# A change to a kernel

A Trainium2 kernel in raw Bass. Each change is traced through the code before it is run; then its result is given, and at the end why.

## The inputs

From the reference program:

~~~python
D_MODEL = 1024
BATCH = 1
SEQ = 1024
DEPTH = 1
DEC_BATCH = 8
DEC_SEQ = 8
PAST_LEN = 4096
PAGE_SIZE = 128
ATT_HEADS = 8
N_KV_HEADS = 2
HEAD_DIM = 64
ATT_WIDTH = ATT_HEADS * HEAD_DIM
ROPE_THETA = 500000.0
IDX_HEADS = 8
IDX_DIM = 64
TOPK_MAX = 256
Q_BLOCK = 128
GDN_HEADS = 4
GDN_DK = 128
GDN_DV = 128
GDN_WIDTH = GDN_HEADS * GDN_DV
GDN_CONV_DIM = 2 * GDN_HEADS * GDN_DK + GDN_WIDTH
CONV_K = 4
GDN_CHUNK = 64
MIX_WIDTH = ATT_WIDTH + GDN_WIDTH
D_FF = 2816
LN_EPS = 1e-5
NORM_EPS = 1e-6
DEEP_ALPHA = (2 * DEPTH) ** 0.25
DEEP_BETA = (8 * DEPTH) ** -0.25
SPLITS = (ATT_WIDTH, N_KV_HEADS * HEAD_DIM, N_KV_HEADS * HEAD_DIM, IDX_HEADS * IDX_DIM, IDX_DIM, IDX_HEADS,
          GDN_CONV_DIM, GDN_WIDTH, GDN_HEADS, GDN_HEADS)
IN_WIDTH = sum(SPLITS)
SPLIT_POINTS = tuple(int(s) for s in np.cumsum(SPLITS)[:-1])
kernel_name = 'dsa_gdn_macaron_deepnorm_step'
~~~

The reference program's inputs, by name, type and shape:

~~~text
x_prompt: float32 [1, 1024, 1024]
x_sample: float32 [8, 8, 1024]
cache_k: float32 [1, 320, 128, 2, 64]
cache_v: float32 [1, 320, 128, 2, 64]
cache_kidx: float32 [1, 320, 128, 64]
state_gdn: float32 [1, 8, 4, 128, 128]
state_conv: float32 [1, 8, 3, 1536]
page_table: int32 [8, 32]
ffn1_w_gate: float32 [1, 1024, 2816]
ffn1_w_up: float32 [1, 1024, 2816]
ffn1_w_down: float32 [1, 2816, 1024]
ln1_g: float32 [1, 1024]
ln1_b: float32 [1, 1024]
w_in: float32 [1, 1024, 3408]
conv_w: float32 [1, 4, 1536]
a_log: float32 [1, 4]
dt_bias: float32 [1, 4]
gdn_norm_w: float32 [1, 128]
w_o: float32 [1, 1024, 1024]
ln2_g: float32 [1, 1024]
ln2_b: float32 [1, 1024]
ffn2_w_gate: float32 [1, 1024, 2816]
ffn2_w_up: float32 [1, 1024, 2816]
ffn2_w_down: float32 [1, 2816, 1024]
ln3_g: float32 [1, 1024]
ln3_b: float32 [1, 1024]
~~~

## The kernel

This version passes the check below. Parts that the changes do not touch are left out, as marked.

~~~python
from contextlib import ExitStack
import numpy as np
import concourse.bass as bass
from concourse import mybir
F32 = mybir.dt.float32
F32R = mybir.dt.float32r
BF16 = mybir.dt.bfloat16
I32 = mybir.dt.int32
ALU = mybir.AluOpType
ACT = mybir.ActivationFunctionType
AX = mybir.AxisListType
P = 128
D = 1024
KT = D // P
PROMPT = 1024
DEC_B, DEC_T = 8, 8
SAMPLE = DEC_B * DEC_T
NT = PROMPT + SAMPLE
SLICES = 3
SL = 364
USED = (SL, SL, NT - 2 * SL)
TP = SLICES * SL
TILES = 9
D_FF = 2816
FB = D_FF // P
CHUNKS = FB // 2
ALPHA = 2.0 ** 0.25
LN_EPS = 1e-5
NORM_EPS = 1e-6
def tile_width(t):
    return P if t < PROMPT // P else SAMPLE
def slices(t):
    return [slice(s * SL, (s + 1) * SL) for s in range(t)]
class Scope:
    def __init__(self, nc, ctx, name, side="left"):
        self.nc, self.ctx, self.name, self.side = nc, ctx, name, side
    def sb(self, name, shape, dt=F32):
        return self.ctx.enter_context(self.nc.sbuf_tensor(f"{self.name}_{name}", shape, dt, side=self.side))
    def ps(self, name, shape, dt=F32):
        return self.ctx.enter_context(self.nc.psum_tensor(f"{self.name}_{name}", shape, dt))
    def sem(self, name):
        return self.nc.alloc_semaphore(f"{self.name}_{name}")
class Named(dict):
    def __init__(self, sc):
        super().__init__()
        self.sc = sc
    def __missing__(self, name):
        self[name] = self.sc.sem(name)
        return self[name]
def three_pass(pe, out, w_hi, w_lo, x_hi, x_lo, ks, start=True, stop=True):
    last = None
# ... lines 52 to 57 left out
def load_tokens(nc, x_prompt, x_sample, ident, res, x_hi, x_lo, raws, w_gate, w_up):
    with ExitStack() as ctx:
        sc = Scope(nc, ctx, "load")
        rows = sc.sb("rows", [P, 2, D])
        turned = sc.ps("turned", [P, 2, KT, P])
        rows_in = [sc.sem("rows_in0"), sc.sem("rows_in1")]
        turned_done, hi_done, lo_done, res_done, pads = (sc.sem(n) for n in (
            "turned_done", "hi_done", "lo_done", "res_done", "pads"))
        block = ctx.enter_context(nc.Block())
        @block.sync
        def _(sp):
            for t in range(TILES):
                w = tile_width(t)
                src = x_prompt[0, t * P:(t + 1) * P, :] if t < TILES - 1 else x_sample.rearrange("b t d -> (b t) d")
                if t >= 2:
                    sp.wait_ge(turned_done, t - 1)
                sp.dma_start(rows[0:w, t % 2, :], src).then_inc(rows_in[t % 2], 16)
        @block.gpsimd
        def _(pool):
            load_first(pool, raws, w_gate, w_up, sc.sem("first_in"))
        @block.tensor
        def _(pe):
            for t in range(TILES):
                w = tile_width(t)
                pe.wait_ge(rows_in[t % 2], 16 * (t // 2 + 1))
# ... lines 83 to 88 left out
                last.then_inc(turned_done, 1)
        @block.scalar
        def _(act):
            for t in range(TILES):
                w, c = tile_width(t), t * P
                act.wait_ge(turned_done, t + 1)
                act.activation(x_hi[:, :, c:c + w], turned[:, t % 2, :, 0:w], ACT.Copy).then_inc(hi_done, 1)
        @block.vector
        def _(dve):
            for buf in (x_hi, x_lo, res):
                dve.memset(buf[:, :, NT:TP].bitcast(F32) if buf is not res else buf[:, :, NT:TP], 0.0)
            for t in range(TILES):
                w, c = tile_width(t), t * P
                dve.wait_ge(hi_done, t + 1)
                dve.tensor_scalar(res[:, :, c:c + w], turned[:, t % 2, :, 0:w], ALPHA, None,
                                  ALU.mult).then_inc(res_done, 1)
                dve.tensor_tensor(x_lo[:, :, c:c + w], turned[:, t % 2, :, 0:w],
                                  x_hi[:, :, c:c + w].bitcast(F32), ALU.subtract).then_inc(lo_done, 1)
def first_weights(sc, name):
    return {k: sc.sb(f"{name}_raw_{k}", [P, 1024]) for k in "gu"}
def load_first(eng, raws, w_gate, w_up, sem):
    for kind, w in (("g", w_gate), ("u", w_up)):
# ... lines 111 to 119 stand in the diff
        lo = {k: sc.sb(f"lo_{k}", [P, 1024], F32R) for k in "gu"}
        d_hi = sc.sb("hi_d", [P, 2, 1024], F32R)
        d_lo = sc.sb("lo_d", [P, 2, 1024], F32R)
        act_buf = sc.sb("hidden", [P, 2, TP])
        h_hi = sc.sb("h_hi", [P, 2, 2, TP], F32R)
# ... lines 125 to 130 stand in the diff
        gate_filled, up_filled, down_filled = (sc.sem(n) for n in ("gate_filled", "up_filled", "down_filled"))
        silu_done, mul_done, hhi_done, hlo_done, added_a, added_b = (sc.sem(n) for n in (
            "silu_done", "mul_done", "hhi_done", "hlo_done", "added_a", "added_b"))
        filled = {"g": gate_filled, "u": up_filled}
        block = ctx.enter_context(nc.Block())
        def weight_block(w, n):
            return w[0, :, bass.ts(n, P)].rearrange("(k p) f -> p k f", p=P)
        def load(eng, kind, n, first):
            if not first:
                eng.wait_ge(wlo_done[kind], n)
            if kind == "d":
                src = w_down[0, bass.ts(n, P), :]
                dst = raw["d"][:, :]
            else:
                src = weight_block(w_gate if kind == "g" else w_up, n)
                dst = raw[kind][:, :].rearrange("p (k f) -> p k f", k=KT)
            eng.dma_start(dst, src).then_inc(raw_in[kind], 16)
        @block.sync
        def _(sp):
            with sp.Fori(1, FB) as n:
                load(sp, "g", n, False)
                load(sp, "u", n, False)
# ... lines 153 to 158 stand in the diff
            with pool.Fori(1, FB - 2) as n:
                load(pool, "d", n, False)
        @block.tensor
        def _(pe):
            def gates(g, par, first=False):
                for fb in range(2):
                    n = g * 2 + fb
                    pe.wait_ge(wlo_done["g"], n + 1)
                    if fb == 1 or not first:
                        pe.wait_ge(silu_done, n)
                    if fb == 0 and not first:
                        pe.wait_ge(added_a, g * 4 - 4)
                    three_pass(pe, ps_a, lambda k: hi["g"][:, k * P:(k + 1) * P],
                               lambda k: lo["g"][:, k * P:(k + 1) * P],
                               lambda k: x_hi[:, k], lambda k: x_lo[:, k], range(KT)).then_inc(gate_filled, 1)
                    pe.wait_ge(wlo_done["u"], n + 1)
                    if fb == 1 or not first:
                        pe.wait_ge(mul_done, n)
                    if fb == 0 and not first:
                        pe.wait_ge(added_b, g * 4 - 4)
# ... lines 179 to 184 stand in the diff
                    pe.wait_ge(wlo_done["u"], FB + 1)
                else:
                    pe.wait_ge(wlo_done["d"], d * 2 + 2)
                pe.wait_ge(hlo_done, d * 2 + 2)
                if last:
                    pe.wait_ge(added_a, d * 4)
                    pe.wait_ge(added_b, d * 4)
                for m in range(8):
# ... lines 193 to 196 left out
                    else:
                        pe.wait_ge(added_a if m % 2 == 0 else added_b, d * 4 + m // 2)
# ... lines 199 to 204 left out
            gates(0, 0, first=True)
            with pe.Fori(0, CHUNKS // 2) as i:
                gates(i * 2 + 1, 1)
                down(i * 2, 0)
# ... lines 209 to 216 stand in the diff
                gates(i * 2 + 2, 0, False, False)
                down(i * 2 + 1, False)
            gates(CHUNKS - 2, 1, False, False)
            down(CHUNKS - 3, False)
            gates(CHUNKS - 1, 0, False, True)
            down(CHUNKS - 2, False, True)
            down(CHUNKS - 1, True)
        @block.scalar
        def _(act):
            def weight_hi(kind, n, first=False):
                if not first:
                    act.wait_ge(raw_in[kind], n * 16)
                    act.wait_ge(filled[kind], n)
# ... lines 230 to 239 stand in the diff
                    act.wait_ge(gate_filled, n + 1)
                    if not first:
                        act.wait_ge(hlo_done, n - 1)
                    act.activation(act_buf[:, fb, :].rearrange("p (s c) -> p s c", s=SLICES), ps_a[:, :, 0:SL],
                                   ACT.Silu).then_inc(silu_done, 1)
                    if not (last and fb == 1):
                        weight_hi("g", n + 1)
                    act.wait_ge(mul_done, n + 1)
                    if not first:
                        act.wait_ge(down_filled, g * 8 - 8)
                    act.activation(h_hi[:, par, fb, :], act_buf[:, fb, :], ACT.Copy).then_inc(hhi_done, 1)
                    if not (last and fb == 1):
# ... lines 252 to 281 stand in the diff
                    if not (last and fb == 1):
                        weight_lo("g", n + 1)
                    dve.wait_ge(silu_done, n + 1)
                    dve.wait_ge(up_filled, n + 1)
                    hid = act_buf[:, fb, :].rearrange("p (s c) -> p s c", s=SLICES)
                    dve.tensor_tensor(hid, hid, ps_b[:, :, 0:SL], ALU.mult).then_inc(mul_done, 1)
                    dve.wait_ge(hhi_done, n + 1)
                    dve.tensor_tensor(h_lo[:, par, fb, :], act_buf[:, fb, :], h_hi[:, par, fb, :].bitcast(F32),
# ... lines 290 to 316 stand in the diff
def norm(nc, name, g, b, ident, ones_mean, res, x_hi, x_lo, resid_out=None, early=None, store=None):
    with ExitStack() as ctx:
        sc = Scope(nc, ctx, name)
        gb = sc.sb("gb", [P, 2, KT])
        sq = sc.sb("sq", [P, 2, KT, SL])
        eps = sc.sb("eps", [P, 1])
        table = sc.sb("table", [P, 1])
        rstd = sc.sb("rstd", [P, SLICES, SL])
        mean = sc.ps("mean", [P, SLICES, 512])
        var = sc.ps("var", [P, 2, 512])
        if store is not None:
            turned = sc.ps("turned", [P, 3, 4, P])
            rows = sc.sb("rows", [P, 3, D])
        s = Named(sc)
        block = ctx.enter_context(nc.Block())
        cols = slices(SLICES)
        last_slice = [((t + 1) * P - 1 if t < TILES - 1 else NT - 1) // SL for t in range(TILES)]
        @block.sync
        def _(sp):
            column_load(sp, gb[:, 0, :], g[0], s["gb_in"])
            column_load(sp, gb[:, 1, :], b[0], s["gb_in"])
            if resid_out is not None:
                for i in range(SLICES):
                    for h in range(2):
                        sp.wait_ge(s["made"], KT * i + 4 * h + 4)
                        sp.dma_start(resid_out[4 * h:4 * h + 4, :, cols[i]].rearrange("k p c -> p k c"),
                                     res[:, 4 * h:4 * h + 4, cols[i]]).then_inc(s["res_out"], 16)
                sp.wait_ge(s["res_out"], 32 * SLICES)
            if early is not None:
                early(sp, s["early_in"])
            if store is not None:
                y_prompt, y_sample = store
                for t in range(TILES):
                    w = tile_width(t)
                    dst = (y_prompt[0, t * P:(t + 1) * P, :] if t < TILES - 1
                           else y_sample.rearrange("b t d -> (b t) d"))
                    sp.wait_ge(s["copied"], 2 * t + 2)
                    sp.dma_start(dst, rows[0:w, t % 3, :]).then_inc(s[f"out_done{t % 3}"], 16)
# ... lines 355 to 357 left out
        def _(pe):
# ... lines 359 to 363 left out
            def variances(i):
                pe.wait_ge(s["squared"], i + 1)
                if i >= 2:
                    pe.wait_ge(s["std_done"], i - 1)
                for k in range(KT):
                    last = pe.matmul(var[:, i % 2, 0:SL], ones_mean[:, :], sq[:, i % 2, k, :],
                                     start=k == 0, stop=k == KT - 1)
                last.then_inc(s["var_done"], 1)
# ... lines 372 to 395 left out
        def _(act):
# ... lines 397 to 405 left out
            def shift(i, h):
                act.wait_ge(s["squared"], i + 1)
                act.wait_ge(s["scaled"], 2 * i + h + 1)
                for k in range(4 * h, 4 * h + 4):
                    act.activation(res[:, k, cols[i]], res[:, k, cols[i]], ACT.Identity, scale=gb[:, 0, k:k + 1],
                                   bias=gb[:, 1, k:k + 1]).then_inc(s["made"], 1)
                if x_hi is not None:
                    act.wait_ge(s["made"], KT * i + 4 * h + 4)
                    act.activation(x_hi[:, 4 * h:4 * h + 4, cols[i]], res[:, 4 * h:4 * h + 4, cols[i]], ACT.Copy
                                   ).then_inc(s["hi_done"], 1)
# ... lines 416 to 431 left out
        def _(dve):
            def centre(i):
                dve.wait_ge(s["mean_done"], i + 1)
                dve.tensor_tensor(res[:, :, cols[i]], res[:, :, cols[i]],
                                  mean[:, i, 0:SL].unsqueeze(1).to_broadcast([P, KT, SL]),
                                  ALU.subtract).then_inc(s["centred"], 1)
            def invert(i):
                dve.wait_ge(s["std_done"], i + 1)
                dve.reciprocal(rstd[:, i, :], rstd[:, i, :]).then_inc(s["inverted"], 1)
            def scale(i):
                dve.wait_ge(s["inverted"], i + 1)
                dve.wait_ge(s["squared"], i + 1)
                dve.wait_ge(s["centred"], i + 1)
                for h in range(2):
                    r = res[:, 4 * h:4 * h + 4, cols[i]]
                    dve.tensor_tensor(r, r, rstd[:, i, :].unsqueeze(1).to_broadcast([P, 4, SL]), ALU.mult
                                      ).then_inc(s["scaled"], 1)
            def low(i, h):
                if x_hi is not None:
                    dve.wait_ge(s["hi_done"], 2 * i + h + 1)
                    dve.wait_ge(s["made"], KT * i + 4 * h + 4)
                    x = slice(4 * h, 4 * h + 4)
                    dve.tensor_tensor(x_lo[:, x, cols[i]], res[:, x, cols[i]], x_hi[:, x, cols[i]].bitcast(F32),
                                      ALU.subtract)
            def copy(i):
                for t in range(TILES):
# ... lines 458 to 460 left out
                    for half in range(2):
                        n = 2 * t + half
                        dve.wait_ge(s["turned_done"], n + 1)
                        if t >= 3:
                            dve.wait_ge(s[f"out_done{t % 3}"], 16 * (t // 3))
                        dve.tensor_copy(rows[0:w, t % 3, half * 512:half * 512 + 512].rearrange(
                            "p (k f) -> p k f", k=4), turned[0:w, n % 3, :, :]).then_inc(s["copied"], 1)
            dve.memset(eps[:, :], LN_EPS).then_inc(s["eps_set"], 1)
# ... lines 469 to 476 left out
            scale(1)
            copy(0)
            low(1, 0)
            invert(2)
            scale(2)
            low(1, 1)
            copy(1)
# ... lines 484 to 489 stand in the diff
CONV_K = 4
QKV_BLOCKS = 12
W_Q, W_K, W_V, W_QI, W_KI, W_WI, W_QKV, W_Z, W_BA = 0, 512, 640, 768, 1280, 1344, 1352, 2888, 3400
ROT = HD // 4
# ... lines 494 to 502 left out
def rope_tables():
    half = ROT // 2
# ... lines 505 to 513 left out
def index_work():
# ... lines 515 to 517 left out
    for c, pair in enumerate(pairs):
        for h in range(0, 8, 2):
            for part, head in ((0, h), (1, h + 1), (0, h + 1), (1, h)):
                t, lo, hi = pair[part]
                work.append((2 * c + part, t, head, lo, hi))
    return work
INDEX_FROM, INDEX_TO = 7, 12
SEARCH_BITS = {14: 2, 15: 2, 16: 1, 17: 2, 18: 2, 19: 2, 20: 4, 21: 1, 22: 2, 23: 2, 24: 3, 25: 3, 26: 3, 27: 3}
def spare_slots(n, k):
# ... lines 527 to 532 left out
    if INDEX_FROM <= n < INDEX_TO:
        first = (n - INDEX_FROM) * 16 + 2 * k
# ... lines 535 to 542 left out
def project(nc, w_in, cos_in, sin_in, causal_in, conv_w, state_conv, a_log, dt_bias, ident, ones, x_hi, x_lo,
# ... lines 544 to 548 left out
    before = {}
# ... lines 550 to 553 left out
    with ExitStack() as ctx:
        sc = Scope(nc, ctx, "proj")
        raw = sc.sb("raw", [P, 2, 1024])
# ... lines 557 to 575 left out
        ps = [sc.ps("ps_a", [P, SLICES, 512]), sc.ps("ps_b", [P, SLICES, 512])]
# ... lines 577 to 582 left out
        rows = shared[0:27, TILES * P + TP:TILES * P + TP + QKV_BLOCKS * P]
# ... lines 584 to 587 left out
        block = ctx.enter_context(nc.Block())
        arrived, total, vec_blocks = [], [0, 0], [0]
        for n, (kind, _, parts) in enumerate(plan):
# ... lines 591 to 838 left out
            def weight_lo(n):
                dve.wait_ge(s["whi_done"], n + 1)
                if plan[n][0] == "wba":
                    v = lambda b: b[:, n % 2, :].rearrange("p (k f) -> p k f", k=KT)[:, :, 0:16]
                    dve.tensor_tensor(v(w_lo), v(raw), v(w_hi).bitcast(F32), ALU.subtract).then_inc(s["wlo_done"], 1)
                else:
                    dve.tensor_tensor(w_lo[:, n % 2, :], raw[:, n % 2, :], w_hi[:, n % 2, :].bitcast(F32),
                                      ALU.subtract).then_inc(s["wlo_done"], 1)
# ... lines 847 to 1012 left out
        sc = Scope(nc, ctx, "delta")
        cur = sc.sb("cur", [P, 2, 12, P])
        q_n, m, x, tt, gu, x1, o = (sc.sb(n, [P, 2, GH, P]) for n in ("q_n", "m", "x", "tt", "gu", "x1", "o"))
# ... lines 1016 to 1025 left out
        block = ctx.enter_context(nc.Block())
        @block.sync
        def _(sp):
            for c in range(n_chunks):
                if c >= 2:
                    sp.wait_ge(s["turned"], c - 1)
                sp.dma_start(cur[:, c % 2], qkv_in[:, :, c * P:(c + 1) * P]).then_inc(s[f"staged{c % 2}"], 16)
            sp.wait_ge(s["state_done"], n_chunks)
            sp.dma_start(state_out, state[:, :, :]).then_inc(s["state_stored"], 16)
            sp.wait_ge(s["state_stored"], 16)
        @block.gpsimd
        def _(pool):
            def store(c):
                pool.wait_ge(s["o_done"], c + 1)
                pool.dma_start(o_out[c], o[:, c % 2].rearrange("p h v -> p (h v)")).then_inc(s[f"o_stored{c % 2}"], 16)
            for c in range(n_chunks):
                store(c)
            for g in range(2):
                pool.wait_ge(s[f"o_stored{g}"], 16 * pairs)
# ... lines 1045 to 1393 left out
    cols = slice(PROMPT, NT)
    upper, strict, causal_t, levels = masks
    with ExitStack() as ctx:
        sc = Scope(nc, ctx, "sdelta")
# ... lines 1398 to 1405 left out
        gu, x1, m, pt, x, y, tt = (sc.sb(i, [n, GH, n]) for i in ("gu", "x1", "m", "pt", "x", "y", "tt"))
# ... lines 1407 to 1419 left out
        block = ctx.enter_context(nc.Block())
        state_rows = state[:, :, :, :].rearrange("p b h v -> p (b h) v")
        @block.sync
        def _(sp):
            sp.dma_start(cur[:, :, :], qkv_in[:, :, cols]).then_inc(s["staged"], 16)
            sp.dma_start(state_rows, state_in.rearrange("b h k v -> k (b h) v")).then_inc(s["state_loaded"], 16)
            sp.wait_ge(s["o_done"], 1)
            sp.dma_start(o_out, o[:, :, :].rearrange("p h v -> p (h v)")).then_inc(s["stored"], 16)
            for h in range(GH):
                sp.wait_ge(s["state_added"], h + 1)
                sp.dma_start(state_out[:, h].rearrange("b k v -> k b v"), state[:, :, h, :]).then_inc(s["stored"], 16)
            sp.wait_ge(s["stored"], 16 * (GH + 1))
        @block.gpsimd
        def _(pool):
            for dst, src in later_tables:
                pool.dma_start(dst, src).then_inc(s["later_in"], 16)
# ... lines 1436 to 1554 left out
                dve.tensor_tensor(dst[:, :, :], src[0:n], over_cols(scale, P), ALU.mult).then_inc(s["scaled"], 1)
# ... lines 1556 to 1608 left out
PAGES = 32
# ... lines 1610 to 1630 left out
    _, numbers = nc.values_load_multi_w_load_instructions(pages[0:1, slot:slot + 4], engines=(engine,))
# ... lines 1632 to 1635 left out
    pairs, chunks, bufs = DEC_B // 2, PAGES // 4, 8
# ... lines 1637 to 1642 left out
        sc = Scope(nc, ctx, "ixs")
        raw = sc.sb("raw", [P, bufs, 4, P])
# ... lines 1645 to 1654 left out
        turned = sc.ps("turned", [P, 2, 512])
        dots = sc.ps("dots", [P, 2, 512])
        total = sc.ps("total", [P, 2, 512])
# ... lines 1658 to 1661 left out
        block = ctx.enter_context(nc.Block())
# ... lines 1663 to 1671 left out
        def _(sp):
            for n in range(total_steps):
                load_step(sp, mybir.EngineType.SP, "sp", n)
        @block.gpsimd
        def _(pool):
            for n in range(total_steps):
                load_step(pool, mybir.EngineType.Pool, "pool", n)
# ... lines 1679 to 1805 left out
    cols = []
    for _, w, total, eng in items:
        a = eng == "act"
        cols.append([w - TOPK + 1, 2 * TOPK - 1 - w, 2 if a else 1, -total if a else 0])
    table = np.broadcast_to(np.array(cols, np.float32).T[None], (P, 4, len(cols)))
# ... lines 1811 to 1820 left out
        self.table, self.bits = sc.sb(f"{name}_table", [P, 4, n]), sc.sb(f"{name}_bits", [P, TOP_BITS + n], I32)
        self.found, self.cand, self.hit, self.low, self.high = (
            sc.sb(f"{name}_{i}", [P, n], I32) for i in ("found", "cand", "hit", "low", "high"))
# ... lines 1824 to 1826 left out
        t, w, _, _ = self.items[i]
# ... lines 1828 to 1875 left out
        found, low, high, hit = (x[:, :] for x in (self.found, self.low, self.high, self.hit))
# ... lines 1877 to 1916 left out
        self.parts = sc.sb(f"{name}_parts", [P, 2 * ACT_PARTS])
# ... lines 1918 to 1951 left out
    for k, (n, a, _) in enumerate(slots):
# ... lines 1953 to 1958 left out
        sc = Scope(nc, ctx, "att")
        probs = sc.sb("probs", [P, 2, 2, PROMPT])
        probs_t = sc.sb("probs_t", [P, 2, 2, 8, P])
        peak, low = sc.sb("peak", [P, 4]), sc.sb("low", [P, 4])
# ... lines 1963 to 1971 left out
        turned = sc.ps("turned", [P, 2, 4, P])
# ... lines 1973 to 1975 left out
        block = ctx.enter_context(nc.Block())
# ... lines 1977 to 1979 left out
        def _(sp):
            for i, t in enumerate(order + [TILES - 1]):
                cols = slice(t * P, t * P + tile_width(t))
                sp.dma_start(q[:, :, cols], q_in[:, :, cols].rearrange("j p c -> p j c")).then_inc(s[f"q_in{i}"], 16)
            sp.wait_ge(s[f"q_in{TILES - 1}"], 16)
# ... lines 1985 to 2212 left out
    pairs, chunks, bufs, lag = DEC_B // 2, PAGES // 4, 4, 10
    total = pairs * chunks
    owner = {0: ("sp", "sp", "act", "sp"), 1: ("act", "pool", "pool", "pool")}
    with ExitStack() as ctx:
        sc = Scope(nc, ctx, "ats")
# ... lines 2218 to 2228 left out
        low = sc.sb("low", [P, 2])
        sums = sc.sb("sums", [P, 2, chunks + 1])
        norm = sc.sb("norm", [P, 2])
        out = sc.sb("out", [P, 2, HD])
        turned = sc.ps("turned", [P, 2, 512])
# ... lines 2234 to 2239 left out
        block = ctx.enter_context(nc.Block())
# ... lines 2241 to 2276 left out
        def _(sp):
            for j in range(4):
                sp.dma_start(q[:, j, :], q_in[j, :, PROMPT:NT]).then_inc(s["q_in"], 16)
            load_all(sp, mybir.EngineType.SP, "sp")
        @block.gpsimd
        def _(pool):
            load_all(pool, mybir.EngineType.Pool, "pool")
# ... lines 2284 to 2509 left out
def mixer_output(nc, w_o, res_in, mix_hi, mix_lo, res):
    with ExitStack() as ctx:
        sc = Scope(nc, ctx, "wo")
        raw = sc.sb("raw", [P, 2, 1024])
        w_hi = sc.sb("w_hi", [P, 2, 1024], F32R)
        w_lo = sc.sb("w_lo", [P, 2, 1024], F32R)
        ps = [sc.ps("ps_a", [P, SLICES, 512]), sc.ps("ps_b", [P, SLICES, 512])]
        s = Named(sc)
        block = ctx.enter_context(nc.Block())
# ... lines 2519 to 2531 left out
        def _(pool):
            for par in range(2):
                pool.wait_ge(s[f"raw_in{par}"], 48)
            for m in range(KT):
                pool.dma_start(res[:, m, :], res_in[m]).then_inc(s["res_in"], 16)
# ... lines 2537 to 2566 left out
        def _(dve):
# ... lines 2568 to 2572 left out
            def low(m):
                dve.wait_ge(s["hi_made"], m + 1)
                dve.tensor_tensor(w_lo[:, m % 2, :], raw[:, m % 2, :], w_hi[:, m % 2, :].bitcast(F32),
                                  ALU.subtract).then_inc(s["lo_made"], 1)
# ... lines 2577 to 2605 left out
def load_constants(nc, name, pairs, casts=(), zeros=()):
    with ExitStack() as ctx:
        sc = Scope(nc, ctx, name)
        s = Named(sc)
        block = ctx.enter_context(nc.Block())
        @block.sync
        def _(sp):
            for dst, src in pairs:
                sp.dma_start(dst, src).then_inc(s["in"], 16)
            sp.wait_ge(s["in"], 16 * len(pairs))
        @block.vector
        def _(dve):
            for buf in zeros:
                dve.memset(buf[:, :, :], 0.0)
            dve.wait_ge(s["in"], 16 * len(pairs))
            for dst, src in casts:
                dve.tensor_copy(dst, src)
def decoder_step(nc, a, t, out):
# ... lines 2624 to 2626 left out
    res_d = dram("scratch_res", [KT, P, TP])
# ... lines 2628 to 2630 left out
    with ExitStack() as ctx:
        sc = Scope(nc, ctx, "main")
        ident, ones, ones_mean = (sc.sb(n, [P, P]) for n in ("ident", "ones", "ones_mean"))
        with nc.cleanup_on_exit():
            load_constants(nc, "tables", [(ident[:, :], t["ident"]), (ones[:, :], t["ones"]),
                                          (ones_mean[:, :], t["ones_mean"])])
        with ExitStack() as keep:
            with ExitStack() as c1:
                m = Scope(nc, c1, "first")
                x_hi = m.sb("x_hi", [P, KT, TP], F32R)
                x_lo = m.sb("x_lo", [P, KT, TP], F32R)
# ... lines 2642 to 2655 stand in the diff
                wi_tok = r.sb("wi_tok", [P, TILES, 8])
                beta, gate = r.sb("beta", [P, TILES, GH]), r.sb("gate", [P, TILES, GH])
                unit = r.sb("unit", [P, TILES, 8])
                qi_s = r.sb("qi_s", [P, 4, SAMPLE])
# ... lines 2660 to 2673 left out
            with ExitStack() as c2:
# ... lines 2675 to 2679 left out
                squares = b.sb("squares", [P, TILES, GH])
                with ExitStack() as c3:
                    bias_p = Scope(nc, c3, "cut", side="right").sb("bias_p", [P, sum(WIDTHS)], BF16)
                    scores_s = Scope(nc, c3, "index", side="right").sb("scores_s", [P, WIDE])
# ... lines 2684 to 2725 left out
                    with nc.cleanup_on_exit():
                        attend_prompt(nc, ident[:, :], ident_bf[:, :], later_bf[:, :], q, k_t, v_tok, top_s,
                                      bias_p, bias_s, mix_hi, mix_lo, a["gdn_norm_w"], q_d, z_d, o_d, squares)
                with nc.cleanup_on_exit():
                    attend_sample(nc, ident[:, :], a["cache_k"].rearrange("l n p k d -> l n p (k d)"),
                                  a["cache_v"].rearrange("l n p k d -> l n p (k d)"), q_d, k_t, v_tok, sel_bf, pages,
                                  bias_s, mix_hi, mix_lo)
# ... lines 2733 to 2738 stand in the diff
                norm(nc, "ln2", a["ln2_g"], a["ln2_b"], ident, ones_mean, res, mix_hi, mix_lo,
# ... lines 2740 to 2749 stand in the diff
_OUTS = {"y_prompt": (1, 1024, 1024), "y_sample": (8, 8, 1024), "k_prompt": (1, 1, 1024, 2, 64),
         "v_prompt": (1, 1, 1024, 2, 64), "kidx_prompt": (1, 1, 1024, 64), "gdn_prompt": (1, 1, 4, 128, 128),
         "conv_prompt": (1, 1, 3, 1536), "k_sample": (1, 8, 8, 2, 64), "v_sample": (1, 8, 8, 2, 64),
# ... lines 2753 to 2766 left out
~~~

## The check

Each version is built for the chip and then run in the instruction-level simulator with its race detector on. The run must end, and the outputs must be finite and agree with the reference within bounds. A version can fail by a data race, a semaphore race, a deadlock, NaN or inf, wrong values, a read of memory that it has not written, or a refusal by the build. The simulator fills memory that was never written with NaN and refuses most reads of bytes that still belong to an earlier tile. The race detector takes semaphore waits and drains, with what follows from them, as order. Queue order serves between TensorE's matmuls and transposes, except in the row-tile case below; on another engine it does not order a compute instruction's write after an earlier compute instruction's read, whatever the distance. It also counts as data races, when nothing orders them, two engines on one PSUM bank and 32-partition quadrant, reads included; two matmuls from different row tiles of one tiling mode into one bank and quadrant; and two Pool instructions in which different Q7 cores both read or both write the same 16 partitions, the cores being counted from each operand's start partition. A wait on an engine's compute instruction covers its earlier compute instructions. Most reads of SBUF or PSUM bytes last written under another tensor's name are refused, padding included.

## Change 1, to the kernel above

~~~diff
--- before.py
+++ after.py
@@ -111,9 +111,14 @@
         eng.dma_start(raws[kind][:, :].rearrange("p (k f) -> p k f", k=KT),
                       w[0, :, 0:P].rearrange("(k p) f -> p k f", p=P)).then_inc(sem, 16)
     eng.wait_ge(sem, 32)
-def ffn(nc, name, w_gate, w_up, w_down, res, x_hi, x_lo, raws, weigh=False):
+def ffn(nc, name, w_gate, w_up, w_down, res, x_hi, x_lo, raws, ident, ones_mean, rstd_tok, rstd=None, weigh=False,
+        rows_in=()):
     with ExitStack() as ctx:
         sc = Scope(nc, ctx, name)
+        total = sc.sb("total", [P, TP])
+        row_mean = sc.sb("row_mean", [P, 2])
+        eps, table = sc.sb("eps", [P, 1]), sc.sb("table", [P, 1])
+        var = sc.sb("var", [P, TILES])
         raw = dict(raws, d=sc.sb("raw_d", [P, 1024]))
         res_scaled, pads_set = sc.sem("res_scaled"), sc.sem("pads_set")
         hi = {k: sc.sb(f"hi_{k}", [P, 1024], F32R) for k in "gu"}
@@ -125,6 +130,9 @@
         h_lo = sc.sb("h_lo", [P, 2, 2, TP], F32R)
         ps_a = sc.ps("ps_a", [P, SLICES, 512])
         ps_b = sc.ps("ps_b", [P, SLICES, 512])
+        stat = sc.ps("stat", [P, 2, 512])
+        cols = slices(SLICES)
+        s = Named(sc)
         raw_in = {k: sc.sem(f"raw_in_{k}") for k in "gud"}
         whi_done = {k: sc.sem(f"whi_done_{k}") for k in "gud"}
         wlo_done = {k: sc.sem(f"wlo_done_{k}") for k in "gud"}
@@ -153,6 +161,10 @@
             for k, kind in enumerate("gu"):
                 sp.wait_ge(wlo_done[kind], FB)
                 sp.dma_start(raw[kind][:, :], w_down[0, bass.ts(FB - 2 + k, P), :]).then_inc(raw_in[kind], 16)
+            for dst, src in rows_in:
+                sp.dma_start(dst, src).then_inc(s["rows_in"], 16)
+            if rows_in:
+                sp.wait_ge(s["rows_in"], 16 * len(rows_in))
         @block.gpsimd
         def _(pool):
             load(pool, "d", 0, True)
@@ -179,6 +191,37 @@
                     three_pass(pe, ps_b, lambda k: hi["u"][:, k * P:(k + 1) * P],
                                lambda k: lo["u"][:, k * P:(k + 1) * P],
                                lambda k: x_hi[:, k], lambda k: x_lo[:, k], range(KT)).then_inc(up_filled, 1)
+                    if first:
+                        residual_means((0, 1) if fb == 0 else (2,))
+            def residual_means(parts):
+                for i in parts:
+                    if i == 0:
+                        pe.wait_ge(s["residual_summed"], KT - 1)
+                    if i == 2:
+                        pe.wait_ge(s["centred"], 1)
+                    pe.matmul(stat[:, i % 2, 0:SL], ones_mean[:, :], total[:, cols[i]], start=True, stop=True
+                              ).then_inc(s["mean_done"], 1)
+            def variances():
+                for part, squares in enumerate((total, act_buf[:, 1])):
+                    if part == 0:
+                        pe.wait_ge(s["stat_cleared"], 1)
+                        pe.wait_ge(s["squares_summed"], KT - 2)
+                    else:
+                        pe.wait_ge(s["squared"], KT)
+                    for t in range(TILES):
+                        w = tile_width(t)
+                        last = pe.matmul(stat[0:w, 1, part * TILES + t:part * TILES + t + 1],
+                                         squares[:, t * P:t * P + w], ones_mean[:, 0:1], start=True, stop=True)
+                    last.then_inc(s["var_done"], 1)
+                if rstd is None:
+                    return
+                pe.wait_ge(s["inverted"], 1)
+                flat = ps_a[:, :, :].rearrange("p s c -> p (s c)")
+                for t in range(TILES):
+                    w = tile_width(t)
+                    last = pe.transpose(flat[:, t * P:t * P + w], rstd_tok[0:w, t:t + 1].to_broadcast([w, P]),
+                                        ident[0:w, 0:w])
+                last.then_inc(s["spread"], 1)
             def down(d, par, last=False):
                 if last:
                     pe.wait_ge(wlo_done["g"], FB + 1)
@@ -209,8 +252,11 @@
                 gates(i * 2 + 2, 0)
                 down(i * 2 + 1, 1)
             down(CHUNKS - 1, 0, last=True)
-        def per_chunk(eng, gates, down):
+            pe.wait_ge(added_a, CHUNKS * 4)
+            variances()
+        def per_chunk(eng, gates, down, begin):
             gates(0, 0, True, False)
+            begin()
             with eng.Fori(0, CHUNKS // 2 - 1) as i:
                 gates(i * 2 + 1, 1, False, False)
                 down(i * 2, False)
@@ -230,10 +276,11 @@
                 act.activation(hi[kind][:, :], raw[kind][:, :], ACT.Copy).then_inc(whi_done[kind], 1)
             def down_hi(d, first=False):
                 for k in range(2):
-                    act.wait_ge(raw_in["d"], (d * 2 + k + 1) * 16)
+                    act.wait_ge(s["row_mean_made"], d * 2 + k + 1)
                     if not first:
                         act.wait_ge(down_filled, d * 8)
-                    act.activation(d_hi[:, k, :], raw["d"][:, :], ACT.Copy).then_inc(whi_done["d"], 1)
+                    act.activation(d_hi[:, k, :], raw["d"][:, :], ACT.Identity, bias=row_mean[:, k:k + 1]
+                                   ).then_inc(whi_done["d"], 1)
             def gates(g, par, first, last):
                 for fb in range(2):
                     n = g * 2 + fb
@@ -252,30 +299,82 @@
                         weight_hi("u", n + 1)
             weight_hi("g", 0, first=True)
             weight_hi("u", 0, first=True)
-            down_hi(0, first=True)
             if weigh:
                 for k in range(KT):
                     act.activation(res[:, k, :], res[:, k, :], ACT.Copy, scale=ALPHA).then_inc(res_scaled, 1)
             def down(d, last, one_left=False):
                 if one_left:
-                    for kind in "gu":
-                        act.wait_ge(raw_in[kind], FB * 16)
+                    for k, kind in enumerate("gu"):
+                        act.wait_ge(s["row_mean_made"], d * 2 + k + 3)
                         act.wait_ge(filled[kind], FB)
-                        act.activation(hi[kind][:, :], raw[kind][:, :], ACT.Copy).then_inc(whi_done[kind], 1)
+                        act.activation(hi[kind][:, :], raw[kind][:, :], ACT.Identity, bias=row_mean[:, k:k + 1]
+                                       ).then_inc(whi_done[kind], 1)
                 elif not last:
                     down_hi(d + 1)
-            per_chunk(act, gates, down)
+                else:
+                    squares()
+            def squares():
+                act.wait_ge(s["eps_set"], 1)
+                act.activation(table[:, :], eps[:, :], ACT.Sqrt)
+                act.wait_ge(hlo_done, FB)
+                act.wait_ge(s["centred"], SLICES)
+                for m in range(KT):
+                    act.wait_ge(added_a if m % 2 == 0 else added_b, (CHUNKS - 1) * 4 + m // 2 + 1)
+                    if m >= 3:
+                        act.wait_ge(s["squares_summed"], m - 2)
+                    act.activation(total[:, :] if m == 0 else act_buf[:, m % 2, :], res[:, m, :], ACT.Square
+                                   ).then_inc(s["squared"], 1)
+                act.wait_ge(s["var_added"], 1)
+                act.activation(var[:, :], var[:, :], ACT.Sqrt, bias=eps[:, :]).then_inc(s["rooted"], 1)
+                if rstd is not None:
+                    act.wait_ge(s["spread"], 1)
+                    act.activation(rstd[:, NT // 2:NT], ps_a[:, :, :].rearrange("p s c -> p (s c)")[:, NT // 2:NT],
+                                   ACT.Copy)
+            per_chunk(act, gates, down, lambda: down_hi(0, first=True))
         @block.vector
         def _(dve):
             def weight_lo(kind, n):
                 dve.wait_ge(whi_done[kind], n + 1)
                 dve.tensor_tensor(lo[kind][:, :], raw[kind][:, :], hi[kind][:, :].bitcast(F32),
                                   ALU.subtract).then_inc(wlo_done[kind], 1)
+            def mean_of_rows(n, k, buf):
+                dve.tensor_reduce(row_mean[:, k:k + 1], buf, AX.X, ALU.add).then_inc(s["row_summed"], 1)
+                dve.wait_ge(s["row_summed"], n + 1)
+                dve.tensor_scalar(row_mean[:, k:k + 1], row_mean[:, k:k + 1], -1.0 / D, None, ALU.mult
+                                  ).then_inc(s["row_mean_made"], 1)
             def down_lo(d):
                 for k in range(2):
+                    dve.wait_ge(raw_in["d"], (d * 2 + k + 1) * 16)
+                    mean_of_rows(d * 2 + k, k, raw["d"][:, :])
                     dve.wait_ge(whi_done["d"], d * 2 + k + 1)
-                    dve.tensor_tensor(d_lo[:, k, :], raw["d"][:, :], d_hi[:, k, :].bitcast(F32),
-                                      ALU.subtract).then_inc(wlo_done["d"], 1)
+                    dve.wait_ge(s["row_mean_made"], d * 2 + k + 1)
+                    dve.scalar_tensor_tensor(d_lo[:, k, :], raw["d"][:, :], row_mean[:, k:k + 1],
+                                             d_hi[:, k, :].bitcast(F32), ALU.add, ALU.subtract
+                                             ).then_inc(wlo_done["d"], 1)
+            def centre(i):
+                dve.wait_ge(s["mean_done"], i + 1)
+                dve.tensor_tensor(res[:, :, cols[i]], res[:, :, cols[i]],
+                                  stat[:, i % 2, 0:SL].unsqueeze(1).to_broadcast([P, KT, SL]),
+                                  ALU.subtract).then_inc(s["centred"], 1)
+            def sum_squares(m):
+                dve.wait_ge(s["squared"], m + 1)
+                if m >= 2:
+                    dve.wait_ge(s["squares_summed"], m - 1)
+                dve.tensor_tensor(total[:, :], total[:, :], act_buf[:, m % 2, :], ALU.add
+                                  ).then_inc(s["squares_summed"], 1)
+            def invert():
+                dve.wait_ge(s["var_done"], 1)
+                dve.tensor_copy(var[:, :], stat[:, 1, 0:TILES]).then_inc(s["var_copied"], 1)
+                dve.wait_ge(s["var_copied"], 1)
+                dve.wait_ge(s["var_done"], 2)
+                dve.tensor_tensor(var[:, :], var[:, :], stat[:, 1, TILES:2 * TILES], ALU.add
+                                  ).then_inc(s["var_added"], 1)
+                dve.wait_ge(s["rooted"], 1)
+                dve.reciprocal(rstd_tok[:, :], var[:, :]).then_inc(s["inverted"], 1)
+                if rstd is not None:
+                    dve.memset(rstd[:, NT:TP], 0.0)
+                    dve.wait_ge(s["spread"], 1)
+                    dve.tensor_copy(rstd[:, 0:NT // 2], ps_a[:, :, :].rearrange("p s c -> p (s c)")[:, 0:NT // 2])
             def gates(g, par, first, last):
                 for fb in range(2):
                     n = g * 2 + fb
@@ -290,27 +389,53 @@
                                       ALU.subtract).then_inc(hlo_done, 1)
                     if not (last and fb == 1):
                         weight_lo("u", n + 1)
+                    if first:
+                        for i in (0, 1) if fb == 0 else (2,):
+                            centre(i)
+            def last_lo(k):
+                kind = "gu"[k]
+                dve.wait_ge(whi_done[kind], FB + 1)
+                dve.wait_ge(s["row_mean_made"], FB - 1 + k)
+                dve.scalar_tensor_tensor(lo[kind][:, :], raw[kind][:, :], row_mean[:, k:k + 1],
+                                         hi[kind][:, :].bitcast(F32), ALU.add, ALU.subtract
+                                         ).then_inc(wlo_done[kind], 1)
             def down(d, last, one_left=False):
                 dve.wait_ge(added_a, d * 4)
                 dve.wait_ge(added_b, d * 4)
+                dve.wait_ge(s["centred"], SLICES)
+                if last:
+                    dve.memset(stat[:, 1, 0:2 * TILES], 0.0).then_inc(s["stat_cleared"], 1)
                 for m in range(8):
-                    if one_left and m == 4:
-                        weight_lo("g", FB)
-                        weight_lo("u", FB)
+                    if one_left and m in (2, 3):
+                        dve.wait_ge(raw_in["gu"[m - 2]], FB * 16)
+                        mean_of_rows(FB - 4 + m, m - 2, raw["gu"[m - 2]][:, :])
+                    if one_left and m in (4, 5):
+                        last_lo(m - 4)
                     dve.wait_ge(down_filled, d * 8 + m + 1)
                     r = res[:, m, :].rearrange("p (s c) -> p s c", s=SLICES)
                     dve.scalar_tensor_tensor(r, (ps_a if m % 2 == 0 else ps_b)[:, :, 0:SL], 0.5, r,
                                              ALU.mult, ALU.add).then_inc(added_a if m % 2 == 0 else added_b, 1)
-                if not last and not one_left:
+                    if last and 2 <= m < KT - 1:
+                        sum_squares(m - 1)
+                    if last and m == KT - 2:
+                        sum_squares(m)
+                if last:
+                    invert()
+                elif not one_left:
                     down_lo(d + 1)
             for ps in (ps_a, ps_b):
                 dve.memset(ps[:, SLICES - 1, USED[-1]:SL], 0.0).then_inc(pads_set, 1)
             weight_lo("g", 0)
             weight_lo("u", 0)
-            down_lo(0)
-            if weigh:
-                dve.wait_ge(res_scaled, KT)
-            per_chunk(dve, gates, down)
+            dve.memset(eps[:, :], LN_EPS).then_inc(s["eps_set"], 1)
+            for k in range(1, KT):
+                if weigh:
+                    dve.wait_ge(res_scaled, k + 1)
+                if k >= 2:
+                    dve.wait_ge(s["residual_summed"], k - 1)
+                dve.tensor_tensor(total[:, :], res[:, 0, :] if k == 1 else total[:, :], res[:, k, :], ALU.add
+                                  ).then_inc(s["residual_summed"], 1)
+            per_chunk(dve, gates, down, lambda: down_lo(0))
 def column_load(eng, dst, vec, sem):
     with eng.bass.allow_non_contiguous_dma(reason="a kilobyte or so of scales"):
         eng.dma_start(dst, vec.rearrange("(k p) -> p k", p=P)).then_inc(sem, 16)
@@ -484,6 +609,106 @@
             low(2, 0)
             low(2, 1)
             copy(2)
+def apply_norm(nc, name, g, b, rstd, res, x_hi, x_lo, resid_out):
+    with ExitStack() as ctx:
+        sc = Scope(nc, ctx, name)
+        gb = sc.sb("gb", [P, 2, KT])
+        s = Named(sc)
+        block = ctx.enter_context(nc.Block())
+        @block.sync
+        def _(sp):
+            column_load(sp, gb[:, 0, :], g[0], s["gb_in"])
+            column_load(sp, gb[:, 1, :], b[0], s["gb_in"])
+            for k in range(0, KT, 2):
+                sp.wait_ge(s["made"], k + 2)
+                sp.dma_start(resid_out[k:k + 2].rearrange("k p c -> p k c"), res[:, k:k + 2, :]
+                             ).then_inc(s["res_out"], 16)
+            sp.wait_ge(s["res_out"], 16 * KT // 2)
+        @block.scalar
+        def _(act):
+            for k in range(KT):
+                act.wait_ge(s["scaled"], k + 1)
+                act.activation(x_hi[:, k, :], res[:, k, :], ACT.Identity, bias=gb[:, 1, k:k + 1]
+                               ).then_inc(s["hi_done"], 1)
+                act.activation(res[:, k, :], res[:, k, :], ACT.Identity, bias=gb[:, 1, k:k + 1]
+                               ).then_inc(s["made"], 1)
+        @block.vector
+        def _(dve):
+            def scale(k):
+                dve.scalar_tensor_tensor(res[:, k, :], res[:, k, :], gb[:, 0, k:k + 1], rstd[:, :],
+                                         ALU.mult, ALU.mult).then_inc(s["scaled"], 1)
+            def low(k):
+                dve.wait_ge(s["hi_done"], k + 1)
+                dve.wait_ge(s["made"], k + 1)
+                dve.tensor_tensor(x_lo[:, k, :], res[:, k, :], x_hi[:, k, :].bitcast(F32), ALU.subtract)
+            dve.wait_ge(s["gb_in"], 32)
+            scale(0)
+            for k in range(1, KT):
+                scale(k)
+                low(k - 1)
+            low(KT - 1)
+def store_norm(nc, name, ident, g_row, b_row, rstd_tok, res, y_prompt, y_sample):
+    banks, bufs = 6, 4
+    with ExitStack() as ctx:
+        sc = Scope(nc, ctx, name)
+        rows = sc.sb("rows", [P, bufs, D])
+        turned = sc.ps("turned", [P, banks, 4, P])
+        s = Named(sc)
+        block = ctx.enter_context(nc.Block())
+        own_shift = [t for t in range(TILES) if t % 2 == 0]
+        @block.sync
+        def _(sp):
+            for t in range(TILES):
+                w = tile_width(t)
+                dst = y_prompt[0, t * P:(t + 1) * P, :] if t < TILES - 1 else y_sample.rearrange("b t d -> (b t) d")
+                if t in own_shift:
+                    sp.wait_ge(s["shifted_dve"], own_shift.index(t) + 1)
+                else:
+                    sp.wait_ge(s["shifted_pool"], t // 2 + 1)
+                sp.dma_start(dst, rows[0:w, t % bufs, :]).then_inc(s[f"out_done{t % bufs}"], 16)
+            for r in range(bufs):
+                sp.wait_ge(s[f"out_done{r}"], 16 * ((TILES - r + bufs - 1) // bufs))
+        @block.tensor
+        def _(pe):
+            for t in range(TILES):
+                w = tile_width(t)
+                for half in range(2):
+                    n = 2 * t + half
+                    if n >= banks:
+                        pe.wait_ge(s["scaled"], n - banks + 1)
+                    for k in range(4):
+                        last = pe.transpose(turned[0:w, n % banks, k, :], res[:, half * 4 + k, t * P:t * P + w],
+                                            ident[:, :])
+                    last.then_inc(s["turned_done"], 1)
+        @block.gpsimd
+        def _(pool):
+            for t in range(1, TILES, 2):
+                w = tile_width(t)
+                pool.wait_ge(s["scaled"], 2 * t + 2)
+                pool.tensor_tensor(rows[0:w, t % bufs, :], rows[0:w, t % bufs, :], b_row[0:w, :], ALU.add
+                                   ).then_inc(s["shifted_pool"], 1)
+        @block.vector
+        def _(dve):
+            def shift(t):
+                w = tile_width(t)
+                dve.wait_ge(s["scaled"], 2 * t + 2)
+                dve.tensor_tensor(rows[0:w, t % bufs, :], rows[0:w, t % bufs, :], b_row[0:w, :], ALU.add
+                                  ).then_inc(s["shifted_dve"], 1)
+            for t in range(TILES):
+                w = tile_width(t)
+                for half in range(2):
+                    n = 2 * t + half
+                    part = slice(half * 512, half * 512 + 512)
+                    dve.wait_ge(s["turned_done"], n + 1)
+                    if t >= bufs:
+                        dve.wait_ge(s[f"out_done{t % bufs}"], 16 * (t // bufs))
+                    dve.scalar_tensor_tensor(rows[0:w, t % bufs, part],
+                                             turned[0:w, n % banks, :, :].rearrange("p k f -> p (k f)"),
+                                             rstd_tok[0:w, t:t + 1], g_row[0:w, part], ALU.mult, ALU.mult
+                                             ).then_inc(s["scaled"], 1)
+                if t - 1 in own_shift:
+                    shift(t - 1)
+            shift(TILES - 1)
 HD = 64
 ATT_H = 8
 GH = 4
@@ -2642,14 +2867,16 @@
                 with ExitStack() as c2:
                     res = Scope(nc, c2, "first").sb("res", [P, KT, TP])
                     raws = first_weights(Scope(nc, c2, "first"), "ffn1")
+                    rstd = Scope(nc, c2, "first").sb("rstd", [P, TP])
+                    rstd_tok = Scope(nc, c2, "first").sb("rstd_tok", [P, TILES])
                     with nc.cleanup_on_exit():
                         load_tokens(nc, a["x_prompt"], a["x_sample"], ident, res, x_hi, x_lo, raws,
                                     a["ffn1_w_gate"], a["ffn1_w_up"])
                     with nc.cleanup_on_exit():
                         ffn(nc, "ffn1", a["ffn1_w_gate"], a["ffn1_w_up"], a["ffn1_w_down"], res, x_hi, x_lo,
-                            raws)
+                            raws, ident, ones_mean, rstd_tok, rstd=rstd)
                     with nc.cleanup_on_exit():
-                        norm(nc, "ln1", a["ln1_g"], a["ln1_b"], ident, ones_mean, res, x_hi, x_lo, resid_out=res_d)
+                        apply_norm(nc, "ln1", a["ln1_g"], a["ln1_b"], rstd, res, x_hi, x_lo, res_d)
                 r = Scope(nc, keep, "main", side="right")
                 k_t, ki_t = r.sb("k_t", [P, TP]), r.sb("ki_t", [P, TP])
                 v_tok = r.sb("v_tok", [P, TILES, P])
@@ -2733,6 +2960,8 @@
         with ExitStack() as c2:
             res = Scope(nc, c2, "second").sb("res", [P, KT, TP])
             raws = first_weights(Scope(nc, c2, "second"), "ffn2")
+            rstd_tok, g_row, b_row = (Scope(nc, c2, "second").sb(n, shape) for n, shape in (
+                ("rstd_tok", [P, TILES]), ("g_row", [P, D]), ("b_row", [P, D])))
             with nc.cleanup_on_exit():
                 mixer_output(nc, a["w_o"], res_d, mix_hi, mix_lo, res)
             with nc.cleanup_on_exit():
@@ -2740,10 +2969,11 @@
                      early=lambda eng, sem: load_first(eng, raws, a["ffn2_w_gate"], a["ffn2_w_up"], sem))
             with nc.cleanup_on_exit():
                 ffn(nc, "ffn2", a["ffn2_w_gate"], a["ffn2_w_up"], a["ffn2_w_down"], res, mix_hi, mix_lo,
-                    raws, weigh=True)
+                    raws, ident, ones_mean, rstd_tok, weigh=True,
+                    rows_in=[(g_row[:, :], a["ln3_g"].partition_broadcast(P)[:, 0, :]),
+                             (b_row[:, :], a["ln3_b"].partition_broadcast(P)[:, 0, :])])
             with nc.cleanup_on_exit():
-                norm(nc, "ln3", a["ln3_g"], a["ln3_b"], ident, ones_mean, res, None, None,
-                     store=(out["y_prompt"], out["y_sample"]))
+                store_norm(nc, "ln3", ident, g_row, b_row, rstd_tok, res, out["y_prompt"], out["y_sample"])
 _INS = ["x_prompt", "x_sample", "cache_k", "cache_v", "cache_kidx", "state_gdn", "state_conv", "page_table",
         "ffn1_w_gate", "ffn1_w_up", "ffn1_w_down", "ln1_g", "ln1_b", "w_in", "conv_w", "a_log", "dt_bias",
         "gdn_norm_w", "w_o", "ln2_g", "ln2_b", "ffn2_w_gate", "ffn2_w_up", "ffn2_w_down", "ln3_g", "ln3_b"]
~~~

### Trace

1. The hunks, in order.
- `ffn` gains SBUF `total` [P, TP], `row_mean` [P, 2], `eps`, `table`, `var` [P, 9], PSUM `stat` [P, 2, 512] and `s = Named(sc)`.
- SP loads `rows_in`.
- PE gains `residual_means` (into `stat[:, i % 2]`) and `variances` (into `stat[:, 1]`, transposes into `ps_a`), the latter after `added_a`.
- `per_chunk` calls `begin()` after the first gates.
- ACT's `down_hi` and `one_left` copies wait on `row_mean_made` and add a bias; `squares` is new.
- DVE gains `mean_of_rows`, `centre`, `sum_squares`, `invert`, `last_lo`, a memset of `stat`, and the residual sum.
- `apply_norm` and `store_norm` replace `norm` for ln1 and ln3, with `rstd`, `rstd_tok`, `g_row`, `b_row`.

2. PSUM space. `ps_a` and `ps_b` take 3 banks each and `stat` 2, so 8 of 8. `store_norm` takes 6. In `flat`, each 128-column transpose lies within one 512-column bank.

3. SBUF space in ffn1, per partition. The constants take 1536 B, `x_hi`, `x_lo`, `res` 3 × 34944, `raws` 8192, `rstd` 4368, `rstd_tok` 36. Inside `ffn`: `total` 4368, `raw_d` 4096, `hi` and `lo` 16384, `d_hi` and `d_lo` 16384, `act_buf` 8736, `h_hi` and `h_lo` 34944, small tiles 52. The sum is 203928 B, about 9000 B under a limit of about 208 KiB.

4. Means in the first gates. DVE makes 7 `residual_summed` increments, each add waiting on the one before, and PE waits for `KT - 1` = 7. Means 0 and 1 go to banks 0 and 1 of `stat`. Can DVE read bank 0 while PE writes it? `centre(0)` waits `mean_done` ≥ 1, and mean 2 waits `s["centred"], 1` before reusing bank 0. `centre(1)` reads bank 1 only. Is the write of `res` in `centre` ordered after DVE's own residual reads? Yes: `mean_done` follows `residual_summed` = 7.

5. `row_mean` and `raw["d"]`. For d = 0, k = 0: wait `raw_in["d"]` 16, reduce, wait `row_summed` 1, scale, `row_mean_made` = 1; ACT waits for 1 and raises `whi_done["d"]`; DVE forms `d_lo`. For d = 1, k = 0 the reduce rewrites `row_mean[:, 0]`, last read by DVE's `d_lo` operation of d = 0 (`wlo_done["d"]` = 1). The wait `raw_in["d"]` 48 comes from Pool load n = 2, which waited `wlo_done["d"]` ≥ 2. That chain orders it, and ACT's read lies before it through `whi_done`.
Blocks 0 to 19 give 20 increments. In `one_left` (d = 9), n = 20 and 21 give 21 and 22; ACT waits `d * 2 + k + 3` = 21, 22, and `last_lo` waits `FB - 1 + k` = 21, 22. The rewrite at m = 2 follows `down_filled` ≥ 74 (m = 1), and PE's `down(9)` waited `wlo_done["d"]` ≥ 20. The earlier readers are covered.

6. Does moving `down_lo(0)` and `down_hi(0)` behind the first gates deadlock? DVE's gates(0) end with `weight_lo("u", 2)` and `centre(2)`. These need ACT's gates(0) and PE's mean 2, none of which needs `wlo_done["d"]`. PE first needs it in `down(0)`, after gates(1), and both engines run `begin()` before their own gates(1). At the end, `last_lo` at m = 4 needs ACT's wait on 21, already given at m = 2. No cycle appears.

7. Squares. ACT's m = 0 writes `total` after `centred` ≥ 3, which follows all PE means and the residual sum. `act_buf` writes follow `hlo_done` = 22. ACT waits `added_a` 41 for m = 0, `added_b` 41 for m = 1, up to `added_b` 44 for m = 7. DVE calls `sum_squares` with 1, 2, 3, 4, 5 at m = 2 to 6, then 6: six increments, and PE waits `KT - 2` = 6. ACT's m = 3 reuses `act_buf[:, 1]` after `squares_summed` ≥ 1, m = 7 after ≥ 5. `sum_squares(6)` needs `squared` 7, needing `added_a` 44 (m = 6, issued just before) and summed ≥ 4. The slots are ordered.

8. The memset of `stat[:, 1, 0:18]` follows `centred` ≥ 3, so PE's mean 1 and `centre(1)` are done. PE's part 0 waits `stat_cleared`. It fills the partitions 64 to 127 that tile 8 leaves unwritten.

9. `stat[:, 1]` during the variances. PE, part 0: nine matmuls into columns 0 to 8 of bank 1, `var_done` = 1. Part 1 waits only `s["squared"], KT`, then writes columns 9 to 17 of the same bank, on partitions 0 to 127 for tiles 0 to 7, and `var_done` = 2.
DVE's `invert` waits `var_done` ≥ 1 and then runs `dve.tensor_copy(var[:, :], stat[:, 1, 0:TILES])`. The wait for `var_done` ≥ 2 comes only after that copy.
Is the copy ordered with part 1's matmuls in either direction? PE never waits on `var_copied`. `squared` = 8 follows `added_b` 44, DVE's m = 7 add, which precedes the copy and so says nothing about it. DVE knows only `var_done` = 1, the last matmul of part 0. The Trainium skill, "PSUM — Partial Sum Buffer", states that two engines on one bank and quadrant collide even on disjoint columns, and the check counts this as a data race. The DVE read and the PE writes share bank 1 of `stat` on all four quadrants with no order. This holds on every schedule, first in ffn1.

10. The spread copies in ffn1, after `spread` = 1. DVE reads `flat[:, 0:544]`, banks 0 and 1 of `ps_a`; ACT reads `flat[:, 544:1088]`, banks 1 and 2. Both wait only on `spread`, so two engines read bank 1 unordered, which the check also counts. This comes later than step 9. The transposes themselves follow `inverted`, which lies after DVE's earlier `ps_a` reads through `added_a` 44.

11. Operands. The `tensor_tensor` operations in `invert` and `centre` take one PSUM input each, and PSUM writes are fp32. The transpose input `rstd_tok[0:w, t:t + 1].to_broadcast([w, P])` has a zero step; the Trainium skill does not say whether that is refused.

12. `apply_norm`. ACT reads `res[:, k]` for `x_hi` and at once rewrites `res[:, k]`, with no wait between. The check gives no queue order to a write after a read on ACT, so this may be a further race, later in the run. `gb` reaches ACT through `scaled`. In `store_norm`, slot reuse waits `out_done`, and bank reuse waits `scaled`.

13. Weighing. The counts close without deadlock, and space fits in ffn1. The unordered bank access of step 9 is certain and is met first, ahead of steps 10 and 12, which are of the same kind. A build refusal of the broadcast transpose is possible but unsupported. The forecast is a data race on bank 1 of `stat` between DVE's copy and PE's part 1 matmuls.

Verdict before the run: it fails with a data race (chance of passing: 3 in 100).

### Result

The version failed with a data race.

~~~text
PsumBankConflict: PSUM bank conflict (core 0): PE WRITE(ffn1_stat) and the earlier DVE READ(ffn1_stat) both use PSUM bank 7, partitions 0-31, and nothing orders them: the earlier instruction is DVE instruction #284 and engine PE is only synchronized with DVE instructions through #283.
Prior Instruction I-2368 : DVE TensorCopy wait:S[ffn1_var_done]>=1 out=[dt.float32@ffn1_var_set:[[9, 128], [1, 9]]] in=[dt.float32@ffn1_stat_set+512:[[1024, 128], [1, 9]]]  update:S[ffn1_var_copied]++1
Current Instruction I-1758 :  PE Matmult wait:S[ffn1_squared]>=8 out=[dt.float32@ffn1_stat_set+521:[[1024, 128], [1, 1]]] in=[dt.float32@main_ones_mean_set:[[128, 128], [1, 1]], dt.float32@ffn1_hidden_set+1092:[[2184, 128], [1, 128]]] start_tensor_calc=True stop_tensor_calc=True tile_size=(128, 128) tile_position=(0, 0) 
~~~

## Trying a fix

Step 9 found this: bank 7 is bank 1 of `ffn1_stat`, DVE #284 is the TensorCopy raising `var_copied`, and PE I-1758 is part 1's first matmul (512 + 9 = 521), which waits only for `squared`. Part 1 must wait for `var_copied`. Steps 10 and 12 name the kindred gaps, also mended.

~~~diff
--- before.py
+++ after.py
@@ -209,4 +209,5 @@
                     else:
                         pe.wait_ge(s["squared"], KT)
+                        pe.wait_ge(s["var_copied"], 1)
                     for t in range(TILES):
                         w = tile_width(t)
@@ -329,5 +330,5 @@
                 if rstd is not None:
                     act.wait_ge(s["spread"], 1)
-                    act.activation(rstd[:, NT // 2:NT], ps_a[:, :, :].rearrange("p s c -> p (s c)")[:, NT // 2:NT],
+                    act.activation(rstd[:, 512:NT], ps_a[:, :, :].rearrange("p s c -> p (s c)")[:, 512:NT],
                                    ACT.Copy)
             per_chunk(act, gates, down, lambda: down_hi(0, first=True))
@@ -375,5 +376,5 @@
                     dve.memset(rstd[:, NT:TP], 0.0)
                     dve.wait_ge(s["spread"], 1)
-                    dve.tensor_copy(rstd[:, 0:NT // 2], ps_a[:, :, :].rearrange("p s c -> p (s c)")[:, 0:NT // 2])
+                    dve.tensor_copy(rstd[:, 0:512], ps_a[:, :, :].rearrange("p s c -> p (s c)")[:, 0:512])
             def gates(g, par, first, last):
                 for fb in range(2):
@@ -631,4 +632,5 @@
                 act.activation(x_hi[:, k, :], res[:, k, :], ACT.Identity, bias=gb[:, 1, k:k + 1]
                                ).then_inc(s["hi_done"], 1)
+                act.wait_ge(s["hi_done"], k + 1)
                 act.activation(res[:, k, :], res[:, k, :], ACT.Identity, bias=gb[:, 1, k:k + 1]
                                ).then_inc(s["made"], 1)
~~~

DVE's copy needs only `var_done` 1 from part 0, so PE's new wait closes no cycle, and the add still waits for 2. A split at column 512 leaves DVE bank 0 of `ps_a` and ACT banks 1 and 2. The `hi_done` wait is met by ACT's instruction just before it. No space or count changes. The remaining risk is a hidden fault in left-out lines or in the values; the other printed chains appear ordered, so a pass is likely. Chance of passing: 85 in 100.

The patched version passed the check.

The run confirms that the patched program passes, though it was not run on a chip. The `var_copied` wait cures the fault and gives up the overlap of part 1's matmuls with DVE's copy. The 512 split gives each engine its own banks of `ps_a`. No run tested that split or the `hi_done` wait alone. The `hi_done` wait answers the check's rule that queue order on ACT does not order a write after an earlier read.

## Why change 1 failed

The rule is in the check and in the Trainium skill, "PSUM — Partial Sum Buffer": two engines on one bank and quadrant collide, disjoint columns included. Before the change, `norm` gave its variances the two banks of `var[:, i % 2]`, and `pe.wait_ge(s["std_done"], i - 1)` guarded each bank's reuse. On a chip, an overlap in time would raise `PSUM_COLLISION` and can corrupt the values read (not run).

The trace in hindsight. Step 9 decided it, with the right pair, bank and missing wait. Step 10's shared bank was never reached in the failing run; the patched version removes it.

Step 12 rests on the check's rule on a write after a read alone: no run reported a race there. The failing run stopped before `apply_norm`, and the patched version has the wait. Step 13 is loose in calling steps 10 and 12 "of the same kind" as step 9: step 12 is a write after a read in SBUF on one engine, not two engines on one PSUM bank.

The runs settle step 11's doubt, since the build accepted the broadcast transpose, and the space question. Step 3 gave no ffn2 total; that would rest on the left-out shapes of `mix_hi` and `mix_lo`.

To carry over. Where a change packs several small results into one PSUM tensor, or splits one PSUM read between two engines, map each access to its bank and quadrant. Disjoint columns of one bank and quadrant still need semaphore order between the engines; otherwise the accesses must go to separate banks or quadrants.
